# A change to a kernel

A Trainium2 kernel in raw Bass. Each change is traced through the code before it is run; then its result is given, and at the end why.

## The inputs

From the reference program:

~~~python
D_MODEL = 1024
BATCH = 1
SEQ = 512
DEPTH = 1
N_FOURIER_GROUPS = 4
FOURIER_GROUP_DIM = 128
FOURIER_WIDTH = N_FOURIER_GROUPS * FOURIER_GROUP_DIM
DIL_PATTERNS = ((128, 1), (512, 4), (2048, 16))
N_DIL_GROUPS = 3
HEADS_PER_DIL_GROUP = 4
DIL_HEAD_DIM = 64
DIL_HEADS = N_DIL_GROUPS * HEADS_PER_DIL_GROUP
DIL_WIDTH = DIL_HEADS * DIL_HEAD_DIM
DIL_OUT_WIDTH = HEADS_PER_DIL_GROUP * DIL_HEAD_DIM
MEM_LEN = 256
MEM_HEADS = 4
MEM_HEAD_DIM = 128
MEM_WIDTH = MEM_HEADS * MEM_HEAD_DIM
N_BRANCHES = 3
COL_A_END = FOURIER_WIDTH
COL_B_END = COL_A_END + 3 * DIL_WIDTH
COL_C_END = COL_B_END + MEM_WIDTH
COL_TOTAL = COL_C_END + N_BRANCHES * D_MODEL
REL_BUCKETS = 32
REL_MAX_DIST = 1024
PEER_HEADS = 8
PEER_KEYS = 128
PEER_EXPERTS = PEER_KEYS * PEER_KEYS
PEER_QUERY_DIM = 128
PEER_HALF = PEER_QUERY_DIM // 2
PEER_TOPK = 16
PEER_CHUNK = 128
ALPHA = (2.0 * DEPTH) ** 0.25
BETA = (8.0 * DEPTH) ** -0.25
LN_EPS = 1e-5
NEG_INF = -1e30
_drawn_inputs = setup_inputs
def setup_inputs(seed: int = 0) -> dict:
    key = jax.random.key(seed)
    ks = jax.random.split(key, 24)
    f32 = jnp.float32
    def nrm(k, shape, scale):
        return jax.random.normal(k, shape, f32) * scale
    return {
        "x": nrm(ks[0], (BATCH, SEQ, D_MODEL), 1.0),
        "mem": nrm(ks[1], (BATCH, MEM_LEN, D_MODEL), 1.0),
        "rel_bias": nrm(ks[2], (REL_BUCKETS, DIL_HEADS), 0.5),
        "ln0_g": 1.0 + nrm(ks[3], (D_MODEL,), 0.02),
        "ln0_b": nrm(ks[4], (D_MODEL,), 0.02),
        "w_in": nrm(ks[5], (DEPTH, D_MODEL, COL_TOTAL), D_MODEL ** -0.5),
        "b_in": nrm(ks[6], (DEPTH, COL_TOTAL), 0.02),
        "w_a": nrm(ks[7], (DEPTH, FOURIER_WIDTH, D_MODEL), FOURIER_WIDTH ** -0.5),
        "w_b": nrm(ks[8], (DEPTH, DIL_OUT_WIDTH, D_MODEL), DIL_OUT_WIDTH ** -0.5),
        "w_c": nrm(ks[9], (DEPTH, MEM_WIDTH, D_MODEL), MEM_WIDTH ** -0.5),
        "w_mem_kv": nrm(ks[10], (DEPTH, D_MODEL, 2 * MEM_WIDTH), D_MODEL ** -0.5),
        "w_o": nrm(ks[11], (DEPTH, D_MODEL, D_MODEL), BETA * D_MODEL ** -0.5),
        "ln1_g": 1.0 + nrm(ks[12], (DEPTH, D_MODEL), 0.02),
        "ln1_b": nrm(ks[13], (DEPTH, D_MODEL), 0.02),
        "w_pq": nrm(ks[14], (DEPTH, D_MODEL, PEER_HEADS * PEER_QUERY_DIM), D_MODEL ** -0.5),
        "sub_keys1": nrm(ks[15], (DEPTH, PEER_KEYS, PEER_HALF), PEER_HALF ** -0.5),
        "sub_keys2": nrm(ks[16], (DEPTH, PEER_KEYS, PEER_HALF), PEER_HALF ** -0.5),
        "u_tab": nrm(ks[17], (DEPTH, PEER_EXPERTS, D_MODEL), D_MODEL ** -0.5),
        "v_tab": nrm(ks[18], (DEPTH, PEER_EXPERTS, D_MODEL), BETA),
        "ln2_g": 1.0 + nrm(ks[19], (DEPTH, D_MODEL), 0.02),
        "ln2_b": nrm(ks[20], (DEPTH, D_MODEL), 0.02),
    }
def setup_inputs(seed=0):
    import zlib
    import numpy as np
    out = dict(_drawn_inputs(seed))
    spreads = {}
    factors = {'b_in': 3.191, 'ln2_g': 2.836, 'ln2_b': 2.949}
    for name, (base, spread) in spreads.items():
        noise = np.random.default_rng([zlib.crc32(name.encode()), seed]).standard_normal(out[name].shape)
        drawn = base * np.exp(spread * noise) if base else spread * noise
        out[name] = __import__('jax').numpy.asarray(drawn.astype(out[name].dtype))
    for name, factor in factors.items():
        out[name] = (out[name] * factor).astype(out[name].dtype)
    return out
~~~

## The kernel

This version passes the check below. Parts that the changes do not touch are left out, as marked.

~~~python
from contextlib import ExitStack
import math
import numpy as np
import concourse.bass as bass
from concourse import mybir
F32 = mybir.dt.float32
F32R = mybir.dt.float32r
F16 = mybir.dt.float16
U32 = mybir.dt.uint32
I32 = mybir.dt.int32
ALU = mybir.AluOpType
ACT = mybir.ActivationFunctionType
AX = mybir.AxisListType
P = 128
# ... lines 15 to 18 left out
GT = 2
GW = GT * P
DK = D // P
# ... lines 22 to 26 left out
BUCKETS = 32
# ... lines 28 to 40 left out
KEYS = 128
# ... lines 42 to 47 left out
GN = len(GATHER) * HEADS
STEPS = DN + GN
ROWS = 5
TAB_RING = 3
KEY_ROWS = KEYS
CHUNKS = 2
CW = KEYS // CHUNKS
BT = 8
BI = 4
BATCHES = GW // BT
# ... lines 58 to 62 left out
YO_PAIRS, TAIL_PAIRS = 44, 48
TOP_PAIRS = 8
NORM_PAIRS = 6
REST_PAIRS = 30
TOP_LATE, TOP_SOON, LATEST = 46, 53, 116
X_PAIRS = (22, 0)
V_PAIRS = (100, PAIRS_IN - TAIL_PAIRS - NORM_PAIRS - TOP_PAIRS - REST_PAIRS - sum(X_PAIRS) - 100)
SUM_FROM = TAIL_PAIRS + NORM_PAIRS + TOP_PAIRS + REST_PAIRS - LAG
SUMMED = range(SUM_FROM, SUM_FROM + X_PAIRS[0])
# ... lines 72 to 77 stand in the diff
YO_UNITS = 24
HELD, EXP_AT = 48, 40
ZA, QK, VV, QC, GA = range(0, 2), range(2, 8), range(8, 11), range(11, 13), range(13, 25)
SPLIT = list(QK) + list(QC)
PAIRS = TILES * DIL_HEADS
BRANCH_ORDER = [(2 * jj + i, b) for jj in range(DK // 2) for b in range(3) for i in range(2)]
BRANCH_AT = {key: n for n, key in enumerate(BRANCH_ORDER)}
SIGS = 4
# ... lines 86 to 93 left out
def x_pairs(c, b):
    return chunk_pairs(c) + X_PAIRS[c] * b // BATCHES
def v_pairs(c, i):
    return x_pairs(c, BATCHES) + V_PAIRS[c] * i // CW
def by_vector(n):
    return n - max(0, min(n, SUMMED.stop) - SUMMED.start)
class Units:
    def __init__(self):
        self.index, self.bank, self.reader, self.ordinal, self.before = {}, {}, {}, {}, {}
# ... lines 103 to 105 left out
    def add(self, key, reader, bank=None, width=1):
        if bank is None:
            bank, self.turn = self.turn, (self.turn + 1) % BANKS
        self.before[key] = {self.owner[b] for b in range(bank, bank + width)} - {None}
        for b in range(bank, bank + width):
            self.owner[b] = key
        self.index[key], self.bank[key], self.reader[key] = len(self.index), bank, reader
        self.emptied[reader] += 1
        self.ordinal[key] = self.emptied[reader]
# ... lines 115 to 126 left out
def query_units(g):
    out = [(("h1T", tile, q), "act") for tile in GROUPS[g] for q in range(2)]
    for n in range(HEADS):
        out.append((("Q", g, n), "act"))
        if n >= 1:
            out += score_units(g, n - 1)
    return out + score_units(g, HEADS - 1)
def tail_units():
    first, second = gate_units(0), gate_units(1)
    return (first + out_units(0) + second[:EARLY_NEXT] + query_units(0) + second[EARLY_NEXT:] + out_units(1)
            + query_units(1))
def dense_units():
    out = []
    for e in range(CW):
# ... lines 141 to 152 stand in the diff
    for m in range(2):
        for q in range(2):
            u.add(("memT", m, q), "act")
    for n in range(4):
        u.add(("kT", n), "act")
    for c in range(2):
        for m in range(2):
            u.add(("vm", c, m), "act")
# ... lines 161 to 178 left out
    u.add(("S0", 0), "act", bank=0, width=2)
# ... lines 180 to 184 left out
    for i in range(PAIRS + 1):
        if i + 1 < PAIRS:
            u.add(("S0", i + 1), "act", bank=2 * ((i + 1) % 2), width=2)
        if i == PAIRS:
            for n, (key, reader) in enumerate(tail[:EARLY_GATES]):
                u.add(key, reader, bank=n)
        if i >= 1:
            u.add(("O", i - 1), "dve", bank=6 + i % 2)
        if i < PAIRS:
            u.add(("T0", i), "act", bank=4)
            u.add(("T1", i), "dve", bank=5)
    u.turn = EARLY_GATES
    for key, reader in tail[EARLY_GATES:]:
# ... lines 198 to 206 stand in the diff
def chunk_of(key):
    what, g = key[0:2]
    if what == "h1T":
        return None
    if what == "G":
        return "in", GA[0] + 4 * key[3] + key[2] // 2, g
    if what == "Yo":
        return "abc"[key[3]], key[2] // 2, g
# ... lines 215 to 217 left out
def chunk_plan():
    c = []
    for n in range(4):
        c.append((("kv", n), ("kT", 2 * n + 1) if n < 2 else ("vm", n - 2, 1)))
    for n in list(ZA) + list(QK):
        c.append((("in", n), ("z", 2 * n + 1)))
    for n in QC:
        c.append((("in", n), ("z", 2 * n + 1)))
    for n in VV:
        c.append((("in", n), ("v", n - VV[0], TILES - 1)))
    final = {}
    for key, _ in tail_units():
# ... lines 230 to 234 left out
    for i, (key, last) in enumerate(c):
        slot = i % RING if i < late else (i - late) % LATE_RING
        loads[slot] = loads.get(slot, 0) + 1
        out.append((key, last, slot, held.get(slot), 16 * loads[slot]))
        held[slot] = last
    return out, late
def build(nc, x, mem, rel_bias, ln0_g, ln0_b, w_in, b_in, w_a, w_b, w_c, w_mem_kv, w_o,
# ... lines 242 to 245 left out
    gates_kept = nc.dram_tensor("gates_kept", [CW // GRP, P, GW // KEPT, GRP * KEPT], F32).ap()
    h_kept = nc.dram_tensor("h_kept", [P, GT * D], F32).ap()
# ... lines 248 to 252 left out
    with ctx:
# ... lines 254 to 267 left out
        def at(kb, size):
            return arena[:, kb * K:(kb + size) * K]
        h = at(0, 16).rearrange("p (r d) -> p r d", r=TILES)
        hT = at(16, 16).rearrange("p (k s) -> p k s", k=DK)
        gains = at(32, 8).rearrange("p (a d) -> p a d", a=2)
        slot01 = at(40, 16).rearrange("p (s k n) -> p s k n", s=2, k=DK)
        o_0 = at(56, 5).rearrange("p (k s) -> p k s", k=10)
        merged = at(66, 12).rearrange("p (k s) -> p k s", k=DK)
        sig = at(78, 6).rearrange("p (b s) -> p b s", b=SIGS)
        part = at(84, 3).rearrange("p (b s) -> p b s", b=2)
        qT = at(61, 3).rearrange("p (b s) -> p b s", b=2)
        scores = [at(170, 16).rearrange("p (s k) -> p s k", s=GN), at(88, 16).rearrange("p (s k) -> p s k", s=DN)]
        u_ring = at(104, 4 * ROWS).rearrange("p (j d) -> p j d", j=ROWS)
        v_ring = at(124, 4 * ROWS).rearrange("p (j d) -> p j d", j=ROWS)
        ut_ring = at(144, 4 * TAB_RING).rearrange("p (j k e) -> p j k e", j=TAB_RING, k=DK)
# ... lines 283 to 288 stand in the diff
        hotg = [t.rearrange("p (g i e t) -> p g i e t", g=BT // BI, i=2, t=BI)
                for t in (vt_ring[:, TAB_RING - 1, :].bitcast(F16), hotg_1[:])]
        kept = at(170, 8).rearrange("p (j e t) -> p j e t", j=2, t=KEPT)
        gates_back = [t.rearrange("p (q e t) -> p q e t", e=GRP, t=KEPT) for t in (at(8, 8), at(170, 8))]
        slot23 = at(162, 16).rearrange("p (s k n) -> p s k n", s=2, k=DK)
        o_1 = at(146, 15).rearrange("p (k s) -> p k s", k=10)
        zT = at(106, 32).rearrange("p (t s) -> p t s", t=16)
        kT = at(138, 4).rearrange("p (t s) -> p t s", t=4)
        vm = at(142, 4).rearrange("p (m n) -> p m n", m=2)
        v_sb = at(94, 12).rearrange("p (r n) -> p r n", r=TILES)
        B0 = DIL_HEADS * TABLES * P
        bias = arena[:, 66 * K:66 * K + B0].rearrange("p (h j m) -> p h j m", h=DIL_HEADS, j=TABLES)
        prob = at(84, 8).rearrange("p (b k) -> p b k", b=2)
        probT = at(178, 8).rearrange("p (b j q) -> p b j q", b=2, j=8)
        zaT = at(66, 8).rearrange("p (g s) -> p g s", g=4)
        pq = at(74, 16).rearrange("p (r g c) -> p r g c", r=TILES, g=4)
# ... lines 305 to 309 left out
        mask = hT[0:DIL_HEADS, 0:5, :].rearrange("p a b -> p (a b)")[:, 0:TABLES * DELTAS]
        beta = at(56, 10)[0:DIL_HEADS, 0:TABLES * DELTAS]
        o = [o_0, o_1]
        h_back = u_ring[:, 0:GT, :]
        iota_w = at(182, 2).bitcast(U32).rearrange("p (e t) -> p e t", t=BI)
# ... lines 315 to 321 left out
        stats = sb("stats", [P, GT, 2, 6])
# ... lines 323 to 334 left out
        iota_x = sb("iota_x", [P, KEYS, BI], F16)
# ... lines 336 to 342 left out
        keyT = sb("keyT", [P, GW // BI, 2, BI], F16)
        gateT = at(168, 2).bitcast(F16)[:, 0:2 * GW].rearrange("p (g i t) -> p g i t", i=2, t=BI)
        scaled = early[:, 256:512].rearrange("p (i t) -> p i t", i=2)
        diag = at(169, 1).rearrange("p (j n) -> p j n", j=2)
        ps = ctx.enter_context(nc.psum_tensor("ps", [P, BANKS, 512], F32))
        summed_ps = ps[:, 0:2, :].rearrange("p a (b c) -> p (a b) c", c=P)
        y_ps = ps[:, 2:6, :].rearrange("p (r a) b -> p r (a b)", r=GT)
# ... lines 350 to 364 left out
        ut_landed = [sem(f"ut_landed{j}") for j in range(TAB_RING)]
        vt_landed = [sem(f"vt_landed{j}") for j in range(TAB_RING)]
        vt_used = sem("vt_used")
# ... lines 368 to 371 left out
        coef_ready, diag_ready, v_summed, drained = sem("coef_ready"), sem("diag_ready"), sem("v_summed"), sem("drained")
        spilled, gates_out = sem("spilled"), [sem(f"gates_out{j}") for j in range(2)]
        gates_landed, regated = [sem(f"gates_landed{j}") for j in range(2)], sem("regated")
        h_out, h_in, h_scaled = sem("h_out"), sem("h_in"), sem("h_scaled")
        out_ready, out_stored = sem("out_ready"), sem("out_stored")
        def bank(key, lo=0, hi=512):
            return ps[:, units.bank[key], lo:hi]
# ... lines 379 to 383 left out
        def wait_done(eng, key):
            eng.wait_ge(emptied[units.reader[key]], units.ordinal[key])
        def tokens(g):
            return slice(GROUPS[g][0] * P, GROUPS[g][0] * P + WIDTHS[g])
        def attended_of(r):
            return o[0] if r == 0 else o[1][:, :, (r - 1) * P:r * P]
        def query(g, n):
            return qT[:, (g * HEADS + n) % 2, 0:WIDTHS[g]]
# ... lines 392 to 397 stand in the diff
            slot = chunk_at["in", n][2]
            m = SPLIT.index(n)
            high = w_high[m % 2 if n in QK else m - len(QK) + 2]
            return high, slot01[:, slot] if slot < 2 else slot23[:, slot - 2], w_low[slot]
        def quads(ap):
            return ap.rearrange("p (a b) -> p a b", a=4)
        block = ctx.enter_context(nc.Block())
        @block.sync
        def _(sp):
# ... lines 407 to 442 left out
            def u_table(e):
                if e >= TAB_RING:
                    wait_full(sp, ("S", e - TAB_RING))
                sp.dma_start(ut_ring[:, e % TAB_RING], u_cols[e]).then_inc(ut_landed[e % TAB_RING], 16)
            def v_table(e):
                if e >= TAB_RING:
                    sp.wait_ge(vt_used, e - TAB_RING + 1)
                sp.dma_start(vt_ring[:, e % TAB_RING, :], v_tab[0, e * KEYS:(e + 1) * KEYS, :]
                             ).then_inc(vt_landed[e % TAB_RING], 16)
            for e in range(TAB_RING):
                u_table(e)
            sp.wait_ge(h1_ready, TILES)
            sp.dma_start(h_kept.rearrange("p (r d) -> p r d", r=GT), h[:, GT:TILES, :]).then_inc(h_out, 16)
            sp.dma_start(gains[:, 0, :], row(ln2_g[0])).then_inc(ln2_in, 16)
            sp.dma_start(gains[:, 1, :], row(ln2_b[0])).then_inc(ln2_in, 16)
            wait_full(sp, ("Q", 1, HEADS - 1))
            for e in range(TAB_RING - 1):
                v_table(e)
            for e in range(TAB_RING, CW + TAB_RING):
                u_table(e)
            for q in range(GW // KEPT):
# ... lines 464 to 469 stand in the diff
                if j >= 2:
                    sp.wait_ge(regated, j - 1)
                sp.dma_start(gates_back[j % 2].rearrange("p q e t -> p q (e t)"), gates_kept[j]).then_inc(gates_landed[j % 2], 16)
            for j in range(2):
# ... lines 474 to 481 stand in the diff
                    gates_in(e // GRP)
            sp.wait_ge(u_used, GN * TOPK)
            sp.wait_ge(h_out, 16)
            sp.dma_start(h_back, h_kept.rearrange("p (r d) -> p r d", r=GT)).then_inc(h_in, 16)
            for n, t in enumerate(GATHER):
                sp.wait_ge(out_ready, n + 1)
                sp.dma_start(out_rows[t], h[:, t, :]).then_inc(out_stored, 16)
            for n, t in enumerate(DENSE):
                sp.wait_ge(out_ready, GT + n + 1)
# ... lines 491 to 493 left out
        def _(pool):
# ... lines 495 to 497 left out
            nc.gpsimd.iota(iota_w, [[1, KEYS], [0, BI]], base=0, channel_multiplier=0).then_inc(consts, 1)
# ... lines 499 to 547 left out
        def _(pe):
# ... lines 549 to 555 left out
            def mm(dst, lhsT, rhs, start, stop):
                return nc.tensor.matmul(dst, lhsT, rhs, start=start, stop=stop, skip_group_check=True)
            def product(key, dst, pairs):
                begin(key)
                for n, (lhsT, rhs) in enumerate(pairs):
                    last = mm(dst, lhsT, rhs, n == 0, n == len(pairs) - 1)
                last.then_inc(full, 1)
            def transposes(key, srcs):
                begin(key)
                for n, src in enumerate(srcs):
                    last = nc.tensor.transpose(bank(key, n * P, (n + 1) * P), src, ident[:])
                last.then_inc(full, 1)
# ... lines 568 to 598 left out
            def project(n):
                w = chunk(("in", n // 2))
                product(("z", n), bank(("z", n)),
                        [(w[:, k, (n % 2) * P:(n % 2 + 1) * P], hT[:, k, :]) for k in range(DK)])
# ... lines 603 to 606 left out
            for r in range(TILES):
                for gg in range(2):
                    key = ("PQ", r, gg)
                    begin(key)
                    for g in range(2):
                        last = mm(bank(key, g * 256, (g + 1) * 256), zaT[:, 2 * gg + g, r * P:(r + 1) * P], chan,
                                  True, True)
                    last.then_inc(full, 1)
            wait_done(pe, ("PQ", TILES - 1, 1))
            pe.wait_ge(fourier_in, 32)
            for g in range(4):
                key = ("Y", g)
                begin(key)
                for lo, table, part_of in ((0, cos_t, pq[:, :, g, 0:P]), (EVEN, sin_t, pq[:, :, g, P:2 * P])):
                    for r in range(TILES):
                        last = mm(bank(key, lo, lo + table.shape[2]), part_of[:, r, :], table[:, r, :],
                                  r == 0, r == TILES - 1)
                last.then_inc(full, 1)
# ... lines 625 to 636 left out
            def raw_scores(i):
# ... lines 638 to 642 left out
                mm(two_banks(key, 768, 1024), zT[:, 12 + hd, toks], kT[:, hd, :], True, True)
                mm(two_banks(key, 0, 512), zT[rows, hd // 2, toks], zT[rows, 6 + hd // 2, :], True, True)
                for g in (1, 2):
                    last = mm(two_banks(key, 384 + 128 * g, 512 + 128 * g), zT[rows, 2 * g + hd // 2, toks],
                              zT[rows, 6 + 2 * g + hd // 2, toks], True, True)
                last.then_inc(full, 1)
            def attended(i):
# ... lines 650 to 654 left out
                for j in range(6):
                    tile, g = (j, 0) if j < 4 else (r, j - 3)
                    col = g * 256 + (hd // 2) * P
                    mm(bank(key, 0, P), v_sb[:, tile, col:col + P], probT[:, i % 2, j, :], j == 0, j == 5)
                for m in range(2):
                    last = mm(bank(key, P, 2 * P), vm[:, m, hd * P:(hd + 1) * P], probT[:, i % 2, 6 + m, :],
                              m == 0, m == 1)
                last.then_inc(full, 1)
            def tail_unit(key):
                what, g = key[0:2]
                if what == "G":
                    j, b = key[2:]
                    w = chunk(chunk_of(key))
                    product(key, bank(key, 0, WIDTHS[g]), [(w[:, k, (j % 2) * P:(j % 2 + 1) * P], hT[:, k, tokens(g)])
# ... lines 669 to 686 left out
                elif what == "Q":
# ... lines 688 to 691 left out
                    product(key, bank(key, 0, WIDTHS[g]), [(w[:, k, (n % 2) * P:(n % 2 + 1) * P], hT[:, k, tokens(g)])
                                                           for k in range(DK)])
                elif what == "SC":
                    n, half = key[2:]
                    wait_done(pe, ("Q", g, n))
                    begin(key)
                    for i, tile in enumerate(score_tiles(g)[half]):
                        r = tile - GROUPS[g][0]
                        last = mm(bank(key, i * 2 * KEYS, (i + 1) * 2 * KEYS), query(g, n)[:, r * P:(r + 1) * P],
                                  KK[:], True, True)
                    last.then_inc(full, 1)
# ... lines 703 to 710 left out
            for c in range(3):
                w = chunk(("in", VV[0] + c))
                for r in range(TILES):
                    product(("v", c, r), bank(("v", c, r), 0, CHUNK),
                            [(hT[:, k, r * P:(r + 1) * P], w[:, k, :]) for k in range(DK)])
# ... lines 716 to 730 left out
            for key, _ in tail[EARLY_GATES:]:
                tail_unit(key)
            def table_dots(e):
                key = ("S", e)
                pe.wait_ge(ut_landed[e % TAB_RING], 16 * (e // TAB_RING + 1))
                product(key, bank(key, 0, GW), [(ut_ring[:, e % TAB_RING, k, :], hT[:, k, GW:2 * GW]) for k in range(DK)])
            def scatter(b):
# ... lines 738 to 745 stand in the diff
                        last = mm(into, hots[:, b % 2, t // BI, 1, :, t % BI], hotg[b % 2][:, t // BI, i, :, t % BI],
                                  i == 0, i == 1)
                last.then_inc(full, 1)
            def weigh(n):
                j = n - SUMMED.start
                if j == 0:
                    for e in range(CW - 2, CW):
                        wait_done(pe, ("S", e))
                pe.wait_ge(v_landed[n % ROWS], landed_at(n))
                pe.wait_ge(diag_ready, j + 1)
                for half in range(2):
# ... lines 757 to 762 stand in the diff
                    pe.wait_ge(spilled, BATCHES)
                if e >= CW and e % GRP == 0:
                    pe.wait_ge(regated, (e - CW) // GRP + 1)
# ... lines 766 to 773 stand in the diff
                table_dots(e)
                if e == CW - 4:
                    for r in range(GT):
                        tail_unit(("ET", r))
# ... lines 778 to 793 stand in the diff
            def take(key, dst, src, func=ACT.Copy, **kw):
                wait_full(sca, key)
                nc.scalar.activation(dst, src, func, **kw).then_inc(done, 1)
            for m in range(2):
                for q in range(2):
                    take(("memT", m, q), memT[:, 4 * q:4 * q + 4, m * P:(m + 1) * P], quads(bank(("memT", m, q))))
            for n in range(4):
                take(("kT", n), kT[:, n, :], bank(("kT", n), 0, MEM))
            for c in range(2):
                for m in range(2):
                    take(("vm", c, m), vm[:, m, c * CHUNK:(c + 1) * CHUNK], bank(("vm", c, m), 0, CHUNK))
            take(("bT",), bT[:], bank(("bT",), 0, 50))
            wait_done(sca, ("bT",))
            wait_done(sca, ("beta", 5))
            for r in range(TILES):
                for q in range(2):
                    take(("h0T", r, q), hT[:, 4 * q:4 * q + 4, r * P:(r + 1) * P], quads(bank(("h0T", r, q))))
            for n in range(4):
                take(("z", n), zaT[:, n, :], bank(("z", n)), ACT.Identity, bias=bT[:, n:n + 1])
            for n in list(range(4, 16)) + list(range(22, 26)):
                place = n - 4 if n < 16 else n - 10
                take(("z", n), zT[:, place, :], bank(("z", n)), ACT.Identity, bias=bT[:, n:n + 1])
            def exps(i):
                sca.wait_ge(nm_ready, i + 1)
                if i >= 2:
                    wait_full(sca, ("T1", i - 2))
# ... lines 820 to 825 left out
            for i in range(PAIRS):
                if i + 1 < PAIRS:
                    exps(i + 1)
                if i >= 2:
                    wait_full(sca, ("O", i - 2))
                take(("T0", i), probT[:, i % 2, 0:4, :], quads(bank(("T0", i))))
            def tail_unit(key):
                what, g = key[0:2]
                if what == "G":
                    j, b = key[2:]
                    at_n = BRANCH_AT[j, b]
                    if at_n >= SIGS or g >= 1:
                        wait_done(sca, ("Yo", g - (at_n < SIGS)) + BRANCH_ORDER[at_n - SIGS])
                    n = 2 * GA[0] + 8 * b + j
                    take(key, sig[:, at_n % SIGS, 0:WIDTHS[g]], bank(key, 0, WIDTHS[g]), ACT.Sigmoid, bias=bT[:, n:n + 1])
                elif what == "h1T":
                    tile, q = key[1:]
                    take(key, hT[:, 4 * q:4 * q + 4, tile * P:(tile + 1) * P], quads(bank(key)))
                elif what == "Q":
                    n = key[2]
                    if n >= 2:
                        wait_full(sca, score_units(g, n - 2)[-1][0])
                    elif g >= 1:
                        wait_full(sca, score_units(g - 1, HEADS - 2 + n)[-1][0])
                    take(key, query(g, n), bank(key, 0, WIDTHS[g]))
                elif what == "SC":
                    n, half = key[2:]
                    if g == 1 and half == 0:
                        take(key, scores[1].rearrange("p (r n) k -> p r n k", r=GT)[:, :, n, :],
                             bank(key).rearrange("p (r k) -> p r k", r=GT))
                    else:
                        take(key, scores[0][:, g * HEADS + n, :], bank(key, 0, 2 * KEYS))
            def gates_of(s):
                sca.wait_ge(best_ready, s + 1)
                nc.scalar.activation(gate[:, s, :], best[:, s, :], ACT.Exp, bias=neg_max[:, s:s + 1],
                                     accum_out=gate_sum[:, s:s + 1]).then_inc(gate_ready, 1)
            def activate(s):
                sca.wait_ge(u_used, (s + 1) * TOPK)
                nc.scalar.activation(act[:, s % 2, :], dots[:, s % 2, :], ACT.Gelu).then_inc(act_ready, 1)
            def after_pairs(lo, hi):
                for p in range(lo, hi):
                    s, k = divmod(p, TOPK)
                    if k == TOPK - 1 and s < GN:
                        activate(s)
# ... lines 870 to 878 stand in the diff
                if j >= 2:
                    sca.wait_ge(v_summed, j - 1)
                nc.scalar.activation(diag[:, j % 2, :], ident[:], ACT.Copy, scale=coef[:, s % 2, k:k + 1]
                                     ).then_inc(diag_ready, 1)
            def spill(b):
                key, (q, i) = ("X", b), divmod(b, KEPT // BT)
                wait_done(sca, key)
                if q >= 2:
                    sca.wait_ge(gates_out[q % 2], 16 * (q // 2))
                bk = units.bank[key]
                nc.scalar.activation(kept[:, q % 2, :, i * BT:(i + 1) * BT].rearrange("p e (k t) -> p k e t", k=2),
                                     ps[:, bk:bk + 2, 4 * CW:8 * CW].rearrange("p k (e t) -> p k e t", t=4),
                                     ACT.Copy).then_inc(spilled, 1)
            tail, n = tail_units(), 0
            for key, reader in tail:
                if reader == "act":
# ... lines 895 to 904 left out
            rest_pairs = lambda e: top_pairs(CW) + REST_PAIRS * max(0, e - 34) // (CW - 34)
            for e in range(CW):
                if e == EXP_AT:
                    sca.wait_ge(logits_ready, 1)
                    nc.scalar.activation(gate[:, GN:STEPS, :], gate[:, GN:STEPS, :], ACT.Exp).then_inc(exps_ready, 1)
                table_acts(e)
                after_pairs(top_pairs(e), top_pairs(e + 1))
                after_pairs(rest_pairs(e), rest_pairs(e + 1))
# ... lines 913 to 925 stand in the diff
            nc.scalar.activation(h_back, h_back, ACT.Copy, scale=ALPHA).then_inc(h_scaled, 1)
        @block.vector
        def _(dve):
            done = emptied["dve"]
            class Chain:
                def __init__(self, base):
                    self.base, self.n = base, 0
                def value(self):
                    return self.base + self.n
                def add(self, *ins):
                    for x in ins:
                        x.then_inc(dve_step, 1)
                        self.n += 1
# ... lines 939 to 944 left out
            def layer_norm(x, tiles, c, landed, value, ready):
                n = len(tiles)
                at_n = slice(tiles[0], tiles[0] + n)
                for m in range(0, n, GT):
                    for i, r in enumerate(tiles[m:m + GT]):
# ... lines 950 to 952 left out
                    c.link(*[nc.vector.bn_aggr(moments[:, r, :], stats[:, i, :, :].rearrange("p a b -> p (a b)"))
                             for i, r in enumerate(tiles[m:m + GT])])
# ... lines 955 to 957 left out
                c.link(nc.vector.tensor_scalar(rs[:, 2, at_n].bitcast(I32), rs[:, 1, at_n].bitcast(I32), -1.0,
                                               RSQRT_GUESS, ALU.mult, ALU.add))
                for _ in range(3):
                    c.link(nc.vector.tensor_tensor(rs[:, 3, at_n], rs[:, 2, at_n], rs[:, 2, at_n], ALU.mult))
                    c.link(nc.vector.tensor_tensor(rs[:, 3, at_n], rs[:, 3, at_n], rs[:, 0, at_n], ALU.mult))
                    c.link(nc.vector.tensor_scalar(rs[:, 4, at_n], rs[:, 3, at_n], -0.5, 1.5, ALU.mult, ALU.add))
                    c.link(nc.vector.tensor_tensor(rs[:, 2, at_n], rs[:, 2, at_n], rs[:, 4, at_n], ALU.mult))
                dve.wait_ge(landed, value)
                for r in tiles:
                    c.link(nc.vector.scalar_tensor_tensor(
                        out=x(r), in0=x(r), scalar=moments[:, r, 0:1], in1=gains[:, 0, :], op0=ALU.subtract,
                        op1=ALU.mult))
                    nc.vector.scalar_tensor_tensor(
                        out=x(r), in0=x(r), scalar=rs[:, 2, r:r + 1], in1=gains[:, 1, :], op0=ALU.mult,
# ... lines 972 to 980 left out
            for b in range(6):
# ... lines 982 to 984 left out
                nc.vector.scalar_tensor_tensor(out=beta[:, lo:hi], in0=bank(key, 0, hi - lo)[0:DIL_HEADS],
                                               scalar=1.0 / SCALE_B, in1=mask[:, lo:hi], op0=ALU.mult,
# ... lines 987 to 1000 left out
            for i in range(2):
                split(hT[:, 4 * i:4 * i + 4, :], hT_high[i], hT_low[:, 4 * i:4 * i + 4, :])
# ... lines 1003 to 1009 left out
            half = P // 2
            for g in range(4):
# ... lines 1012 to 1016 left out
                for at, n, r, to in ((0, P, 1, 0), (P, half, 2, 0), (P + half, half - 1, 0, 1)):
                    even, odd = bank(key, at, at + n), sines[:, at:at + n]
# ... lines 1019 to 1021 left out
                nc.vector.tensor_copy(tile_of(0)[:, 0:P:half], bank(key, ODD, EVEN)).then_inc(done, 1)
# ... lines 1023 to 1027 left out
            def maxima(i):
# ... lines 1029 to 1039 left out
                c.link(nc.vector.tensor_reduce(mx[:, i % 2, 1:2], two_banks(key, 768, 1024), AX.X, ALU.max))
                nc.vector.tensor_scalar(nm[:, i % 2, 0:1], mx[:, i % 2, 0:1], mx[:, i % 2, 2:3], -SCALE_B,
                                        ALU.max, ALU.mult)
                nc.vector.tensor_scalar(nm[:, i % 2, 1:2], mx[:, i % 2, 1:2], -SCALE_C, None, ALU.mult
                                        ).then_inc(nm_ready, 1)
            def normalise(i):
# ... lines 1046 to 1048 left out
                nc.vector.tensor_scalar(prob[:, i % 2, 0:768], prob[:, i % 2, 0:768], rinv[:, i % 2, 0:1], None,
                                        ALU.mult)
                nc.vector.tensor_scalar(prob[:, i % 2, 768:1024], prob[:, i % 2, 768:1024], rinv[:, i % 2, 1:2],
                                        None, ALU.mult).then_inc(prob_ready, 1)
# ... lines 1053 to 1082 left out
            def tail_unit(key):
                what, g = key[0:2]
                wait_full(dve, key)
                if what == "Yo":
# ... lines 1087 to 1089 left out
                    into, gated = merged[:, j, 0:m], part[:, n % 2, 0:m]
                    if b == 0:
                        nc.vector.tensor_tensor(into, sig[:, n % SIGS, 0:m], bank(key, 0, m), ALU.mult
                                                ).then_inc(done, 1)
                    else:
                        c.link(nc.vector.tensor_tensor(gated, sig[:, n % SIGS, 0:m], bank(key, 0, m), ALU.mult))
                        wait_done(dve, ("Yo", g, j, b - 1))
                        nc.vector.tensor_tensor(into, into, gated, ALU.add).then_inc(done, 1)
                elif what == "WO":
# ... lines 1099 to 1101 left out
                    nc.vector.scalar_tensor_tensor(out=h[:, tile, cols], in0=h[:, tile, cols], scalar=ALPHA,
                                                   in1=bank(key, 0, CHUNK), op0=ALU.mult, op1=ALU.add
                                                   ).then_inc(done, 1)
                elif what == "ET":
# ... lines 1106 to 1110 left out
                    c.link(nc.vector.tensor_scalar(scaled[:, r, :], bank(key, 2 * P, 3 * P), GATE_UP, None, ALU.mult))
# ... lines 1112 to 1117 left out
            def top_halves(s):
# ... lines 1119 to 1122 left out
                half = lambda t, x: t[:, x * KEYS:(x + 1) * KEYS]
                for r in range(2):
                    lo, hi = 8 * r, 8 * r + 8
                    src = score_of(s) if r == 0 else s12b
                    c.link(*[nc.vector.max(v12[:, x, lo:hi], half(src, x)) for x in range(2)])
                    c.add(*[nc.vector.max_index(i12[:, x, lo:hi], v12[:, x, lo:hi], half(src, x)) for x in range(2)])
                    if r == 0:
                        c.add(*[nc.vector.match_replace(half(s12b, x), v12[:, x, lo:hi], half(src, x), LOWEST)
                                for x in range(2)])
                    c.wait()
            def top_pairs(s):
# ... lines 1134 to 1144 left out
                if s < GN:
                    nc.vector.tensor_scalar(neg_max[:, s:s + 1], best[:, s, 0:1], -1.0, None, ALU.mult
# ... lines 1147 to 1153 left out
                c.link(nc.vector.tensor_tensor(
                    pick, pick, i12[:].unsqueeze(2).broadcast_to([P, 2, TOPK, TOPK]), ALU.mult))
                if s >= GN:
                    c.add(nc.vector.tensor_reduce(keys_of[:, :, s - GN, :], pick, AX.X, ALU.add))
                else:
                    c.link(nc.vector.tensor_reduce(e12[:], pick, AX.X, ALU.add))
                    nc.vector.scalar_tensor_tensor(out=experts[:, s, :], in0=e12[:, 0, :], scalar=float(KEYS),
                                                   in1=e12[:, 1, :], op0=ALU.mult, op1=ALU.add
                                                   ).then_inc(expert_ready, 1)
            def logits():
                mine = slice(GN, STEPS)
                c.wait()
                nc.vector.tensor_tensor(gate[:, mine, :], best[:, mine, :],
                                        best[:, mine, 0:1].broadcast_to([P, DN, TOPK]), ALU.subtract
                                        ).then_inc(logits_ready, 1)
            def shares():
                mine = slice(GN, STEPS)
                dve.wait_ge(exps_ready, 1)
                c.link(nc.vector.tensor_reduce(gate_sum[:, mine], gate[:, mine, :], AX.X, ALU.add))
                c.link(nc.vector.reciprocal(gate_inv[:, mine], gate_sum[:, mine]))
                nc.vector.tensor_tensor(gate[:, mine, :], gate[:, mine, :],
                                        gate_inv[:, mine].unsqueeze(2).broadcast_to([P, DN, TOPK]), ALU.mult
                                        ).then_inc(shares_ready, 1)
            def one_hots(b):
                if b >= 2:
                    wait_full(dve, ("X", b - 2))
                elif b == 0:
                    wait_done(dve, ("ET", GT - 1))
                    dve.wait_ge(h_out, 16)
                fours = slice(b * BT // BI, (b + 1) * BT // BI)
                n = BT // BI * 2
                wide = lambda t: t[:, fours].rearrange("p g x t -> p (g x) t").unsqueeze(2).broadcast_to([P, n, KEYS, BI])
                c.link(nc.vector.tensor_tensor(
                    hots[:, b % 2].rearrange("p g x e t -> p (g x) e t"),
                    iota_x[:].unsqueeze(1).broadcast_to([P, n, KEYS, BI]), wide(keyT), ALU.is_equal))
                for g in range(BT // BI):
                    last = nc.vector.tensor_tensor(
                        hotg[b % 2][:, g], hots[:, b % 2, g, 0].unsqueeze(1).broadcast_to([P, 2, KEYS, BI]),
                        gateT[:, b * BT // BI + g].unsqueeze(2).broadcast_to([P, 2, KEYS, BI]), ALU.mult)
                last.then_inc(hot_ready, 1)
            def dot(s, k):
# ... lines 1195 to 1199 left out
                nc.vector.tensor_tensor_reduce(row, row, h[:, GATHER[s // HEADS], :], 1.0, 0.0, ALU.mult, ALU.add,
                                               dots[:, s % 2, k:k + 1]).then_inc(u_used, 1)
            def coefficient(s):
# ... lines 1203 to 1208 left out
                nc.vector.scalar_tensor_tensor(
                    out=coef[:, s % 2, :], in0=gate[:, s, :], scalar=gate_inv[:, s:s + 1],
                    in1=act[:, s % 2, :], op0=ALU.mult, op1=ALU.mult).then_inc(coef_ready, 1)
                dve.wait_ge(coef_ready, s + 1)
            def weigh(s, k):
# ... lines 1214 to 1217 left out
                if n % (HEADS * TOPK) == 0:
                    nc.vector.tensor_scalar(y_acc, row, by, None, ALU.mult).then_inc(v_used, 1)
                else:
                    dve.wait_ge(v_used, by_vector(n))
                    nc.vector.scalar_tensor_tensor(out=y_acc, in0=row, scalar=by, in1=y_acc, op0=ALU.mult,
                                                   op1=ALU.add).then_inc(v_used, 1)
            def gathered_norm(i):
# ... lines 1225 to 1227 left out
                c.link(nc.vector.scalar_tensor_tensor(out=parts_of, in0=parts_of, scalar=ALPHA, in1=y_acc,
                                                      op0=ALU.mult, op1=ALU.add))
# ... lines 1230 to 1248 left out
            def take_spread(b):
                key = ("X", b)
                wait_full(dve, key)
                if b == 0:
                    wait_done(dve, ("S", CW - 1))
                mine = acts[:, :, b * BT:(b + 1) * BT].rearrange("p e (k t) -> p k e t", k=2)
                bk = units.bank[key]
                nc.vector.tensor_tensor(mine, ps[:, bk:bk + 2, 0:4 * CW].rearrange("p k (e t) -> p k e t", t=4),
                                        mine, ALU.mult).then_inc(done, 1)
# ... lines 1258 to 1265 stand in the diff
            first_norm(0)
            for n, key in enumerate([key for key in dve_tail if key[1] == 1]):
                tail_unit(key)
                if FIRST_TOPS - 4 < n <= FIRST_TOPS:
                    half = n - (FIRST_TOPS - 3)
                    (top_pairs if half % 2 else top_halves)(half // 2)
                pairs(tail_pairs(n - 1) if n else 0, tail_pairs(n))
            first_norm(1)
            at = TAIL_PAIRS + NORM_PAIRS
            pairs(TAIL_PAIRS, at)
            for i in range(DN):
                top_halves(GN + i)
                top_pairs(GN + i)
                pairs(at + TOP_PAIRS * i // DN, at + TOP_PAIRS * (i + 1) // DN)
            logits()
            at += TOP_PAIRS
            pairs(at, chunk_pairs(0))
            shares()
            for r in range(GT):
                tail_unit(("ET", r))
            one_hots(0)
            for b in range(BATCHES):
                if b + 1 < BATCHES:
# ... lines 1289 to 1293 left out
            nc.vector.tensor_tensor(y_acc, y_acc, summed_ps, ALU.add).then_inc(drained, 1)
            dve.wait_ge(drained, 1)
            for i in range(CW + GATED_LAG):
                if i < CW:
                    pairs(v_pairs(0, i), v_pairs(0, i + 1))
                if i >= GRP - 1 + GATED_LAG and (i - GATED_LAG) % GRP == GRP - 1:
                    regate((i - GATED_LAG) // GRP)
            pairs(v_pairs(1, 0), v_pairs(1, CW))
            gathered_norm(1)
            dve.wait_ge(vt_used, KEYS)
            dve.wait_ge(h_scaled, 1)
            for r in range(GT):
                c.link(nc.vector.scalar_tensor_tensor(out=h_back[:, r, :], in0=y_ps[:, r, :], scalar=1.0 / GATE_UP,
                                                      in1=h_back[:, r, :], op0=ALU.mult, op1=ALU.add))
            layer_norm(lambda r: h_back[:, r - GT, :], list(DENSE), c, ln2_in, 32, out_ready)
def t5_bucket(rel):
    half, exact = BUCKETS // 2, BUCKETS // 4
    n = np.abs(rel)
    nf = np.maximum(n, 1).astype(np.float32)
    large = exact + (np.log(nf / exact) / np.float32(math.log(1024 / exact)) * (half - exact)).astype(np.int32)
    return np.where(rel > 0, half, 0) + np.where(n < exact, n, np.minimum(large, half - 1))
# ... lines 1315 to 1345 left out
def kernel(**inputs):
# ... lines 1347 to 1353 left out
    u_cols = _np.ascontiguousarray(given["u_tab"].reshape(KEYS, KEYS, DK, P).transpose(0, 3, 2, 1))
# ... lines 1355 to 1361 left out
~~~

## The check

Each version is built for the chip and then run in the instruction-level simulator with its race detector on. The run must end, and the outputs must be finite and agree with the reference within bounds. A version can fail by a data race, a semaphore race, a deadlock, NaN or inf, wrong values, a read of memory that it has not written, or a refusal by the build. The simulator fills memory that was never written with NaN and refuses most reads of bytes that still belong to an earlier tile.

## Change 1, to the kernel above

~~~diff
--- before.py
+++ after.py
@@ -72,6 +72,8 @@
 KEPT = 2 * BT
 GRP = 8
 GATED_LAG = 4
+AHEAD = 4
+AHEAD_AT = {BATCHES // 8 + k * BATCHES // AHEAD: k for k in range(AHEAD)}
 FIRST_TOPS = 6
 TOP_PAIR = {TOPK * (s - 2) + TOP_AT: s for s in range(2, GN)}
 TOP_PAIR = {TOP_LATE if s == 4 else TOP_SOON if s == 5 else TOPK * 5 if s == 7 else LATEST if s == 8 else p: s for p, s in TOP_PAIR.items()}
@@ -141,12 +143,14 @@
         out.append((("S", e), "act"))
         if e == CW - 4:
             out += [(("ET", r), "dve") for r in range(GT)]
-    out += [(("X", b), "dve") for b in range(BATCHES)]
-    for c in range(CHUNKS):
-        for i in range(CW):
-            out.append((("V", c * CW + i), None))
-            if c + 1 < CHUNKS:
-                out.append((("S", (c + 1) * CW + i), "act"))
+    for b in range(BATCHES):
+        out.append((("X", b), "dve"))
+        if b in AHEAD_AT:
+            out.append((("S", CW + AHEAD_AT[b]), "act"))
+    for e in range(KEYS):
+        out.append((("V", e), None))
+        if CW + AHEAD + e < KEYS:
+            out.append((("S", CW + AHEAD + e), "act"))
     return out
 def plan():
     u = Units()
@@ -198,9 +202,9 @@
         u.add(key, reader)
     for key, reader in dense_units():
         if key[0] == "S":
-            u.add(key, reader, bank=key[1] % 2)
+            u.add(key, reader, bank=key[1] % 2 + (6 if CW <= key[1] < CW + AHEAD else 0))
         elif key[0] == "X":
-            u.add(key, reader, bank=2 + 2 * (key[1] % 3), width=2)
+            u.add(key, reader, bank=2 + 2 * (key[1] % 2), width=2)
         elif key[0] == "ET":
             u.add(key, reader, bank=6 + key[1])
     return u
@@ -283,6 +287,7 @@
         vt_ring = at(156, 4 * TAB_RING).rearrange("p (j d) -> p j d", j=TAB_RING)
         acts = at(40, 64).rearrange("p (e t) -> p e t", e=CW)
         y_acc = hT[:, :, 0:P]
+        ahead = hT[:, :, P:2 * P].rearrange("p (e r) t -> p e r t", e=AHEAD)
         onehots = arena[:, 8 * K:16 * K].bitcast(F16)
         hots = onehots.rearrange("p (b g x e t) -> p b g x e t", b=2, g=BT // BI, x=2, t=BI)
         hotg_1 = sb("hotg_1", [P, 2 * KEYS * BT], F16)
@@ -392,6 +397,8 @@
         def score_of(s):
             g, i = divmod(s, DN)
             return scores[g][:, i, :]
+        def act_slot(e):
+            return e if e < CW else e - CW - AHEAD
         def landed_at(n):
             return 16 * (n // ROWS + 1)
         def split_chunk(n):
@@ -464,6 +471,9 @@
                 sp.wait_ge(spilled, (q + 1) * KEPT // BT)
                 sp.dma_start(gates_kept[:, :, q, :].rearrange("j p n -> p j n"),
                              kept[:, q % 2].rearrange("p (j e) t -> p j (e t)", e=GRP)).then_inc(gates_out[q % 2], 16)
+                for b in range(q * KEPT // BT, (q + 1) * KEPT // BT):
+                    if b in AHEAD_AT:
+                        u_table(CW + AHEAD_AT[b] + TAB_RING)
             wait_full(sp, ("X", BATCHES - 1))
             v_table(TAB_RING - 1)
             def gates_in(j):
@@ -474,8 +484,8 @@
                 sp.wait_ge(gates_out[j], 16 * (GW // KEPT // 2))
             for e in range(TAB_RING, KEYS):
                 v_table(e)
-                if CW + e < KEYS:
-                    u_table(CW + e)
+                if CW + AHEAD + e < KEYS:
+                    u_table(CW + AHEAD + e)
                 if e < 2 + TAB_RING:
                     gates_in(e - TAB_RING)
                 elif e % GRP == GRP - 1 and 2 * GRP < e < CW + 2:
@@ -738,8 +748,8 @@
                 key = ("X", b)
                 pe.wait_ge(hot_ready, b + 1)
                 begin(key)
-                if b >= 3:
-                    pe.wait_ge(spilled, b - 2)
+                if b >= 2:
+                    pe.wait_ge(spilled, b - 1)
                 for t in range(BT):
                     into = ps[:, units.bank[key] + t // BI, t % BI:BI * KEYS:BI]
                     for i in range(2):
@@ -757,6 +767,10 @@
                     last = mm(ps[:, half, :], diag[:, j % 2, :], v_ring[:, n % ROWS, half * 512:(half + 1) * 512],
                               j == 0, j == len(SUMMED) - 1)
                 last.then_inc(v_summed, 1)
+            def gated(e):
+                if CW <= e < CW + AHEAD:
+                    return ahead[:, e - CW]
+                return acts[:, act_slot(e), :].rearrange("p (r t) -> p r t", r=GT)
             def table_sums(e):
                 if e == 0:
                     wait_done(pe, ("X", BATCHES - 1))
@@ -766,8 +780,7 @@
                 pe.wait_ge(vt_landed[e % TAB_RING], 16 * (e // TAB_RING + 1))
                 for r in range(GT):
                     for half in range(2):
-                        last = mm(y_ps[:, r, half * 512:(half + 1) * 512],
-                                  acts[:, e % CW, r * P:(r + 1) * P],
+                        last = mm(y_ps[:, r, half * 512:(half + 1) * 512], gated(e)[:, r],
                                   vt_ring[:, e % TAB_RING, half * 512:(half + 1) * 512], e == 0, e == KEYS - 1)
                 last.then_inc(vt_used, 1)
             for e in range(CW):
@@ -778,16 +791,17 @@
             for b in range(BATCHES + 1):
                 if b < BATCHES:
                     scatter(b)
+                if b in AHEAD_AT:
+                    table_dots(CW + AHEAD_AT[b])
                 if b >= 1:
                     for p in range(x_pairs(0, b - 1), x_pairs(0, b)):
                         weigh(p - LAG)
-            for c in range(CHUNKS):
-                for i in range(CW):
-                    table_sums(c * CW + i)
-                    if c + 1 < CHUNKS:
-                        if c == 0 and i == 0:
-                            pe.wait_ge(drained, 1)
-                        table_dots((c + 1) * CW + i)
+            for e in range(KEYS):
+                table_sums(e)
+                if e == 0:
+                    pe.wait_ge(drained, 1)
+                if CW + AHEAD + e < KEYS:
+                    table_dots(CW + AHEAD + e)
         @block.scalar
         def _(sca):
             done = emptied["act"]
@@ -870,9 +884,13 @@
                     if p in TOP_PAIR:
                         gates_of(TOP_PAIR[p])
             def table_acts(e):
+                if CW <= e < CW + AHEAD:
+                    take(("S", e), ahead[:, e - CW],
+                         bank(("S", e), 0, GW).rearrange("p (r t) -> p r t", r=GT), ACT.Gelu)
+                    return
                 if e >= CW:
-                    sca.wait_ge(vt_used, e - CW + 1)
-                take(("S", e), acts[:, e % CW, :], bank(("S", e), 0, GW), ACT.Gelu)
+                    sca.wait_ge(vt_used, act_slot(e) + 1)
+                take(("S", e), acts[:, act_slot(e), :], bank(("S", e), 0, GW), ACT.Gelu)
             def diagonal(n):
                 j, (s, k) = n - SUMMED.start, divmod(n, TOPK)
                 sca.wait_ge(coef_ready, s + 1)
@@ -913,13 +931,15 @@
             after_pairs(rest_pairs(CW), chunk_pairs(0))
             for b in range(BATCHES):
                 spill(b)
+                if b in AHEAD_AT:
+                    table_acts(CW + AHEAD_AT[b])
                 after_pairs(x_pairs(0, b), x_pairs(0, b + 1))
                 for p in range(x_pairs(0, b), x_pairs(0, b + 1)):
                     diagonal(p - LAG)
             for c in range(CHUNKS):
                 for i in range(CW):
-                    if c + 1 < CHUNKS:
-                        table_acts((c + 1) * CW + i)
+                    if c + 1 < CHUNKS and CW + AHEAD + i < KEYS:
+                        table_acts(CW + AHEAD + i)
                     after_pairs(v_pairs(c, max(0, i - ACT_LAG)), v_pairs(c, max(0, i + 1 - ACT_LAG)))
                 after_pairs(v_pairs(c, CW - ACT_LAG), v_pairs(c, CW))
             sca.wait_ge(h_in, 16)
@@ -1258,8 +1278,15 @@
             def regate(j):
                 wait_done(dve, ("S", CW + (j + 1) * GRP - 1))
                 dve.wait_ge(gates_landed[j % 2], 16 * (j // 2 + 1))
-                mine = acts[:, j * GRP:(j + 1) * GRP, :].rearrange("p e (q t) -> p q e t", t=KEPT)
-                nc.vector.tensor_tensor(mine, mine, gates_back[j % 2], ALU.mult).then_inc(regated, 1)
+                n = AHEAD if j == 0 else 0
+                if j == 0:
+                    for r in range(GT):
+                        mine = ahead[:, :, r].rearrange("p e (q t) -> p q e t", t=KEPT)
+                        nc.vector.tensor_tensor(mine, mine, gates_back[0][:, r * P // KEPT:(r + 1) * P // KEPT, 0:AHEAD],
+                                                ALU.mult)
+                at = act_slot(CW + j * GRP + n)
+                mine = acts[:, at:at + GRP - n, :].rearrange("p e (q t) -> p q e t", t=KEPT)
+                nc.vector.tensor_tensor(mine, mine, gates_back[j % 2][:, :, n:GRP], ALU.mult).then_inc(regated, 1)
             dve_tail = [key for key, reader in tail_units() if reader == "dve"]
             for key in [key for key in dve_tail if key[1] == 0]:
                 tail_unit(key)
~~~

### Trace

1. Hunks in order.
 - `AHEAD = 4` and the map `AHEAD_AT`.
 - `dense_units`: four S units move among the X units, and the others shift by four.
 - `plan`: S64..S67 on banks 6 and 7, X on two bank pairs instead of three.
 - `ahead`: a view of `hT` columns 128 to 255.
 - `act_slot`: slot of `acts` for late units.
 - sync: `u_table` calls inside the q loop, and a shifted index in the V loop.
 - PE: `scatter` waits on `spilled` one step later; new `gated`; `table_dots` in the X loop; a merged final loop.
 - ACT: `table_acts` has an ahead branch, is called in the X loop, and has shifted calls later.
 - DVE: `regate(0)` splits into three multiplies.

2. The numbers. `BATCHES = GW // BT` = 256/8 = 32. `AHEAD_AT` has keys 4 + 8k, so {4:0, 12:1, 20:2, 28:3}; all lie below 32, so S64..S67 are each issued once. The final loop issues 68 + e for e = 0..59, so S127 is last.

3. Do the `full` and `emptied` ordinals still match? The plan adds X4, S64, ..., X12, S65. PE runs `scatter(b)`, then `table_dots(CW + AHEAD_AT[b])`: same order. The V units have reader None, and the adding loop names only S, X and ET. After X31 both give 68, 69, ..., 127. ACT drains S0..63, S64..67 in the X loop, then `table_acts(CW + AHEAD + i)` for i below 60. Its `spill` increments another semaphore. DVE's ET and X order is unchanged. The counts agree.

4. Do the X units collide on two pairs? X0 uses banks 2-3, X1 4-5, X2 2-3. `begin` for X2 waits for DVE's drain of X0 through `before`. `spill(0)` also reads bank 2; `if b >= 2: pe.wait_ge(spilled, b - 1)` asks for 1 at b = 2, which is spill(0). At b = 31 it asks 30, which is spill(29), the earlier user of that pair. DVE and ACT do not meet in one bank, since `spill` has `wait_done(sca, key)`. Closed.

5. Banks 6 and 7. ET0 and ET1 owned them; S64 and S65 wait for DVE's ET drains through `before`. S66 waits for ACT's drain of S64, S67 for S65. `summed_ps` holds banks 0-1 and `y_ps` 2-5, so neither open accumulation is touched by a start flag: the Trainium skill's PSUM page says a first matmul clears bits over its own bank, and these are others. S68 returns to bank 0 after `drained`; that wait still follows `table_sums(0)` and precedes `table_dots(68)`.

6. Who else holds `hT` columns 128 to 255? `y_acc` has columns 0 to 127, `table_dots` reads 256 to 511. Columns 128 to 255 were read by PE for gate and query units. ACT's first ahead write waits `full` for S64, after those matmuls; the skill's TensorE page says matmuls complete in program order. The view splits eight rows as 4 by 2, each row 128 wide, so `ahead[:, e - CW]` is [128, 2, 128], matching the source `(r t)`. Other aliases may stand in left-out lines 305 to 309 and 315 to 321; none is printed that lies at 16 to 32 KiB in this phase.

7. The u ring. The earlier loop `range(TAB_RING, CW + TAB_RING)` loads up to 66. In the q loop, b = 4 lies in q = 2 and gives `u_table(67)`, b = 12 in q = 6 gives 68, then 69 and 70 at q = 10 and 14. The V loop begins at e = 3 with 71 and ends at e = 59 with 127. No gap or repeat, so `ut_landed` values 16 * (e // 3 + 1) hold. `u_table(67)` overwrites slot 1 only after full S64. One slot never has two loads in flight, since the next waits for the unit that consumed the last.

8. Can the X phase lock up? SP reaches q = 2 when `spilled` is 6; spill(5) follows `table_acts(64)` on ACT, so its S64 wait is already met. S67 needs u 67, loaded at q = 2, long before b = 28. ACT in trip 4 waits for S64, which PE issues right after scatter(4), before weigh in trip 4. PE's scatter(4) wants spill(2), which precedes it on ACT. Weigh in PE trip b needs diagonals of ACT trip b - 1, which need X(b - 1). Diagonal j wants `v_summed` j - 1, two weighs back. Every dependency points backwards. `kept` reuse in `spill` waits only SP's output from q - 2. The middle of the DVE X loop (1289 to 1293) is left out, but the added ACT wait depends only on units already issued.

9. Could the final phase lock? ACT's S68 waits `vt_used` 1, from `table_sums(0)`. PE at e = 64 waits `regated` 1; `regate(0)` wants S71, issued at e = 3. `regate(7)` wants S127, issued at e = 59. SP's `gates_in(2)` at e = 23 waits `regated` 1, and `gates_in(7)` at e = 63 waits 6, where regate(5) needs S111 from e = 43. PE does not wait on `regated` before e = 64. No cycle.

10. Slots of `acts`. S68 goes to slot 0 when `vt_used >= 1`; S100 to slot 32 when it is 33; S127 to slot 59 when it is 60. `gated(68)` reads slot 0, and `gated(127)` slot 59. First-half reads use slot e. S64..67 never touch `acts`, so the X-phase multiplies by `take_spread` keep their operands.

11. `regate(0)`: `ahead[:, :, r]` is [128, 4, 128], rearranged to [128, 8, 4, 16]; gates take q from 8r to 8r + 8 and e 0 to 4: [128, 8, 4, 16]. The third multiply uses `at` = act_slot(68) = 0, slots 0 to 4, with gates e 4 to 8. For j = 1, `at` = 4 covers 72..79; for j = 7, 52 to 60 covers 120..127. All are 4-D SBUF operands from partition 0. The local `at` stays inside `regate`.

12. Does the one increment cover all three multiplies? `regated` is on the last. The skill's VectorE page says the next op starts only when the pipe has emptied unless it is not held; here all inputs and outputs start in quadrant 0, so the overlap is possible, but the queue is strict FIFO and the last, larger write ends after. The last multiply covers 4 × 256 elements a partition against 512 for each of the first two. PE's first use of `ahead` at e = 64 waits for that count. Reads and writes of the three multiplies are disjoint. `gates_in(2)` overwrites `gates_back[0]` only after it too.

13. The riskiest new access is ACT's Gelu write to `ahead` inside `hT`. It is ordered by `wait_full` behind PE's last reads, and its use by `regated`. Bank reuse, ordinals, ring counts and gate indices all close. The forecast is a pass, with the remaining doubt on hidden aliases of those columns.

Verdict before the run: it passes the check (chance of passing: 85 in 100).

### Result

The version passed the check. It also gave the right result on a Trainium2 chip.

## Why change 1 passed

A near version deadlocked:

~~~text
DeadlockException: Deadlock detected!
simulate(): machine quiescent with 40 timeline(s) still parked — deadlock:
  Core 0: ACT waits for PE, PE waits for ACT.
  Core 0: ACT is stuck at I-8703 (EventSemaphore, just before kernel.py:808): vt_used (Sem145) is 3 and must be >= 5. PE I-6735 (Matmult, kernel.py:565) would add 1, but comes 11 instructions after I-6723, where PE is stuck; 124 more instructions would add to it.
~~~

From that version to this one:

~~~diff
--- before.py
+++ after.py
@@ -398,4 +398,6 @@
             g, i = divmod(s, DN)
             return scores[g][:, i, :]
+        def act_slot(e):
+            return e if e < CW else e - CW - AHEAD
         def landed_at(n):
             return 16 * (n // ROWS + 1)
@@ -769,5 +771,5 @@
                 if CW <= e < CW + AHEAD:
                     return ahead[:, e - CW]
-                return acts[:, e % CW, :].rearrange("p (r t) -> p r t", r=GT)
+                return acts[:, act_slot(e), :].rearrange("p (r t) -> p r t", r=GT)
             def table_sums(e):
                 if e == 0:
@@ -888,6 +890,6 @@
                     return
                 if e >= CW:
-                    sca.wait_ge(vt_used, e - CW + 1)
-                take(("S", e), acts[:, e % CW, :], bank(("S", e), 0, GW), ACT.Gelu)
+                    sca.wait_ge(vt_used, act_slot(e) + 1)
+                take(("S", e), acts[:, act_slot(e), :], bank(("S", e), 0, GW), ACT.Gelu)
             def diagonal(n):
                 j, (s, k) = n - SUMMED.start, divmod(n, TOPK)
@@ -1283,5 +1285,6 @@
                         nc.vector.tensor_tensor(mine, mine, gates_back[0][:, r * P // KEPT:(r + 1) * P // KEPT, 0:AHEAD],
                                                 ALU.mult)
-                mine = acts[:, j * GRP + n:(j + 1) * GRP, :].rearrange("p e (q t) -> p q e t", t=KEPT)
+                at = act_slot(CW + j * GRP + n)
+                mine = acts[:, at:at + GRP - n, :].rearrange("p e (q t) -> p q e t", t=KEPT)
                 nc.vector.tensor_tensor(mine, mine, gates_back[j % 2][:, :, n:GRP], ALU.mult).then_inc(regated, 1)
             dve_tail = [key for key, reader in tail_units() if reader == "dve"]
~~~

The tightest place is ACT's first late unit after the X loop. `sca.wait_ge(vt_used, act_slot(e) + 1)` asks S68 for 1. PE's `table_sums(0)` supplies it before `table_dots(68)`. S68 and S70 share bank 0 (`key[1] % 2`), so `table_dots(70)` needs ACT's drain of S68, and that drain is reachable.

The near version kept slot `e % CW` and the wait `e - CW + 1`. S68 then used slot 4 and needed `vt_used` 5. PE runs sums 0, dots 68, sums 1, dots 69, sums 2, dots 70. At dots 70 `vt_used` is 3, and `begin` must wait for ACT's drain of S68. The fifth increment comes from `table_sums(4)`, behind that wait. The message shows ACT at 3 of 5 with PE waiting for ACT, and 1 + 124 = 125 increments left, which is 128 - 3. It does not name PE's key; dots 70 is likely.

The rule comes from the code: a slot may wait only for a sum that PE issues before the same bank's next unit. `act_slot` gives e - 68, and `gated` and `regate` use the same slot, so reads follow the writes: S71 goes to slot 3 and `regate(1)` starts at slot 4.

The trace in hindsight. Step 9 decided it: S68 waits for `vt_used` 1, met by `table_sums(0)`. Step 10 gives the slots that fix that number. Neither traced bank 0's S70 behind S68, the pairing that broke the near version. Step 12 infers that the last multiply ends last from queue order and size; the skill's VectorE page does not state that completion order outright. The simulator's pass and a right chip result showed no harm, which is not a proof of that order. Step 6 rested on unprinted aliases and step 8 on the left-out DVE loop; the simulator pass clears both there.

To carry over. When work is moved ahead in a ring whose producer waits on the consumer's count, recompute the slot and the wait for the first unit after the move, and check that the consumer can reach that count before the next unit of the same PSUM bank.
